# A change to a kernel

A Trainium2 kernel in Tile for eight cores. Each change is traced through the code before it is run; then its result is given, and at the end why.

## The inputs

From the reference program:

~~~python
D_MODEL = 1024
BATCH = 1
SEQ = 2048
DEPTH = 1
CHUNK = 64
HEAD_DIM = 64
N_HEADS_A = 8
N_HEADS_B = 8
D_A = N_HEADS_A * HEAD_DIM
D_B = N_HEADS_B * HEAD_DIM
D_MIX = D_A + D_B
N_LEFT_CHUNKS = 8
BAND_CHUNKS = N_LEFT_CHUNKS + 1
REL_CLIP = 128
Q_BLOCK = 128
D_FF = 2816
CONV_WIDTH = 3
LN_EPS = 1e-5
DEEPNORM_ALPHA = (2.0 * DEPTH) ** 0.25
DEEPNORM_BETA = (8.0 * DEPTH) ** -0.25
PROJ_COLS = 3 * D_A + N_HEADS_A + 3 * D_B
SPLITS = (D_A, 2 * D_A, 3 * D_A, 3 * D_A + N_HEADS_A,
          3 * D_A + N_HEADS_A + D_B, 3 * D_A + N_HEADS_A + 2 * D_B)
kernel_name = "hymba_style_fox_chunkband_convffn_deepnorm"
_drawn_inputs = setup_float32
def setup_float32(seed: int = 0) -> dict:
    key = jax.random.key(0)
    ks = jax.random.split(key, 16)
    f32 = jnp.float32
    x = jax.random.normal(ks[0], (BATCH, SEQ, D_MODEL), f32)
    col_scale = np.ones((PROJ_COLS,), np.float32)
    col_scale[2 * D_A:3 * D_A] = DEEPNORM_BETA
    col_scale[SPLITS[5]:] = DEEPNORM_BETA
    w_in = jax.random.normal(ks[1], (DEPTH, D_MODEL, PROJ_COLS), f32) * (D_MODEL ** -0.5) * jnp.asarray(col_scale)
    b_forget = jax.random.uniform(ks[2], (DEPTH, N_HEADS_A), f32, 2.0, 5.0)
    rel_bias = jax.random.normal(ks[3], (DEPTH, N_HEADS_B, 2 * REL_CLIP + 1), f32) * 0.5
    w_out = jax.random.normal(ks[4], (DEPTH, D_MIX, D_MODEL), f32) * (D_MIX ** -0.5) * DEEPNORM_BETA
    ln1_g = 1.0 + 0.05 * jax.random.normal(ks[5], (DEPTH, D_MODEL), f32)
    ln1_b = 0.02 * jax.random.normal(ks[6], (DEPTH, D_MODEL), f32)
    w_up = jax.random.normal(ks[7], (DEPTH, D_MODEL, 2 * D_FF), f32) * (D_MODEL ** -0.5)
    conv_w = jax.random.normal(ks[8], (DEPTH, CONV_WIDTH, 2 * D_FF), f32) * (CONV_WIDTH ** -0.5)
    conv_b = 0.02 * jax.random.normal(ks[9], (DEPTH, 2 * D_FF), f32)
    w_down = jax.random.normal(ks[10], (DEPTH, D_FF, D_MODEL), f32) * (D_FF ** -0.5) * DEEPNORM_BETA
    ln2_g = 1.0 + 0.05 * jax.random.normal(ks[11], (DEPTH, D_MODEL), f32)
    ln2_b = 0.02 * jax.random.normal(ks[12], (DEPTH, D_MODEL), f32)
    return {"x": x, "w_in": w_in, "b_forget": b_forget, "rel_bias": rel_bias, "w_out": w_out,
            "ln1_g": ln1_g, "ln1_b": ln1_b, "w_up": w_up, "conv_w": conv_w, "conv_b": conv_b,
            "w_down": w_down, "ln2_g": ln2_g, "ln2_b": ln2_b}
def setup_float32(seed=0):
    import zlib
    import numpy as np
    out = dict(_drawn_inputs(seed))
    spreads = {}
    factors = {'rel_bias': 7.119, 'conv_b': 6.395, 'ln2_b': 2.892}
    for name, (base, spread) in spreads.items():
        noise = np.random.default_rng([zlib.crc32(name.encode()), seed]).standard_normal(out[name].shape)
        drawn = base * np.exp(spread * noise) if base else spread * noise
        out[name] = __import__('jax').numpy.asarray(drawn.astype(out[name].dtype))
    for name, factor in factors.items():
        out[name] = (out[name] * factor).astype(out[name].dtype)
    return out
def setup_inputs():
    return {k: jnp.asarray(v).astype(jnp.bfloat16) for k, v in setup_float32(0).items()}
~~~

## The kernel

This version passes the check below.

~~~python
import math
import numpy as np
import concourse.bass as bass
import concourse.tile as tile
from concourse import mybir
from concourse.kernels.custom_comms.mesh import tile_mesh_allgather_device
F32 = mybir.dt.float32
BF = mybir.dt.bfloat16
I32 = mybir.dt.int32
AF = mybir.ActivationFunctionType
OP = mybir.AluOpType
ALPHA = 2.0 ** 0.25
EPS = 1e-5
GROUPS = [list(range(8))]
N_PAIR = 22
EARLY = 15
AXES = ("core_a", "core_b", "hbm")
def input_shard_spec():
    return {
        "rel_bias": (None, AXES, None),
        "b_forget": (None, AXES),
    }
def kernel(tc, ins, outs):
    nc = tc.nc
    x = ins["x"][0]
    w_in = ins["w_in"][0]
    w_out = ins["w_out"][0]
    w_up = ins["w_up"][0]
    w_down = ins["w_down"][0]
    out = outs[0][0]
    pid = nc.partition_id()
    KB = 1024
    pools = []
    def pool(**kw):
        p = tc.tile_pool(**kw)
        pools.append(p)
        return p.__enter__()
    man = pool(name="man", bufs=1)
    cst = pool(name="cst", bufs=1)
    wk = pool(name="wk", bufs=2)
    ps = pool(name="ps", bufs=1, space=bass.MemoryType.PSUM)
    xT = man.tile([128, 8, 2064], BF, name="xT", offset=0)
    wd_a = man.tile([128, 16, 1024], BF, name="wd_a", offset=0)
    wd_b = man.tile([128, 6, 1024], BF, name="wd_b", offset=33 * KB)
    base = 45 * KB
    QA = man.tile([128, 2048], BF, name="QA", offset=base)
    KA = man.tile([128, 2048], BF, name="KA", offset=base + 4 * KB)
    QB = man.tile([128, 2048], BF, name="QB", offset=base + 8 * KB)
    KBt = man.tile([128, 2048], BF, name="KBt", offset=base + 12 * KB)
    V = man.tile([128, 16, 130], BF, name="V", offset=base + 16 * KB)
    base_p = base + 20 * KB + 256
    n_p = 2
    PAs = [man.tile([128, 16, 128], BF, name=f"PA{i}", offset=base_p + i * 5376) for i in range(n_p)]
    PBs = [man.tile([128, 5, 128], BF, name=f"PB{i}", offset=base_p + i * 5376 + 4096) for i in range(n_p)]
    n_late = N_PAIR - EARLY
    late_bytes = n_late * 4 * KB
    end_p = max(base_p + n_p * 5376, base + late_bytes)
    wu_late = [
        man.tile([128, 8, 2, 128], BF, name=f"wul{i}", offset=base + i * 4 * KB) for i in range(n_late)
    ]
    off = (end_p + 31) // 32 * 32
    wo = man.tile([128, 8, 1024], BF, name="wo", offset=off)
    every = man.tile([128, 8, 1024], BF, name="every", offset=off)
    off += 16 * KB
    wu_early = man.tile([128, 8, 2, EARLY * 128], BF, name="wue", offset=off)
    off += EARLY * 4 * KB
    wq = man.tile([128, 8, 128], BF, name="wq", offset=off)
    wk_ = man.tile([128, 8, 128], BF, name="wk_", offset=off + 2 * KB)
    wv = man.tile([128, 8, 129], BF, name="wv", offset=off + 4 * KB)
    rT = man.tile([128, 8, 130], F32, name="rT", offset=off)
    r2s = [man.tile([128, 1024], F32, name=f"r2f{b}", offset=off) for b in range(2)]
    off += 6176
    ident = cst.tile([128, 128], BF, name="ident")
    nc.gpsimd.memset(ident[:], 0.0)
    nc.gpsimd.affine_select(ident[:], ident[:], pattern=[[-1, 128]], compare_op=OP.not_equal, fill=1.0,
                            base=0, channel_multiplier=1)
    tri = cst.tile([128, 128], F32, name="tri")
    nc.gpsimd.memset(tri[:], 1.0)
    nc.gpsimd.affine_select(tri[:], tri[:], pattern=[[1, 128]], compare_op=OP.is_ge, fill=0.0,
                            base=0, channel_multiplier=-1)
    onesf = cst.tile([128, 128], F32, name="onesf")
    nc.gpsimd.memset(onesf[:], 1.0)
    ones_m = cst.tile([128, 128], BF, name="ones_m")
    nc.gpsimd.memset(ones_m[:], 1.0 / 1024.0)
    def wslice(c0, n, reg_mult):
        return w_in[:, bass.ds(pid * reg_mult + c0, n)].rearrange("(k p) c -> p k c", p=128)
    nc.scalar.dma_start(wq[:, :, 0:64], wslice(0, 64, 64))
    nc.scalar.dma_start(wk_[:, :, 0:64], wslice(512, 64, 64))
    nc.scalar.dma_start(wq[:, :, 64:128], wslice(1544, 64, 64))
    nc.scalar.dma_start(wk_[:, :, 64:128], wslice(2056, 64, 64))
    nc.scalar.dma_start(wv[:, :, 0:64], wslice(1024, 64, 64))
    nc.scalar.dma_start(wv[:, :, 64:128], wslice(2568, 64, 64))
    nc.scalar.dma_start(wv[:, :, 128:129], wslice(1536, 1, 1))
    nc.vector.memset(xT[:, :, 0:16], 0.0)
    for h in range(2):
        for kk in range(8):
            nc.sync.dma_start(xT[:, kk, 16 + h * 1024:16 + (h + 1) * 1024],
                              x[h * 1024:(h + 1) * 1024, kk * 128:(kk + 1) * 128], transpose=True)
    bfg = cst.tile([128, 1], BF, name="bfg")
    nc.gpsimd.dma_start(bfg[:], ins["b_forget"][0:1, 0:1].broadcast_to([128, 1]))
    rb_row = cst.tile([1, 384], BF, name="rb_row")
    nc.gpsimd.dma_start(rb_row[:, 0:257], ins["rel_bias"][0])
    nc.gpsimd.tensor_copy(rb_row[:, 257:384], rb_row[:, 256:257].broadcast_to([1, 127]))
    rb_dram = nc.dram_tensor("rb_dram", [1, 384], BF)
    nc.gpsimd.dma_start(rb_dram[:, :], rb_row[:])
    bt_raw = cst.tile([128, 256], BF, name="bt_raw")
    rb_skew = nc.dram_tensor("rb_skew", [128, 400], BF)
    nc.gpsimd.dma_start(rb_skew[:, 0:384], rb_dram[:, :].broadcast_to([128, 384]))
    toep = bass.AP(rb_skew[:, :].tensor, 128, [[399, 128], [1, 256]])
    nc.gpsimd.dma_start(bt_raw[:], toep)
    c_far = cst.tile([128, 1], BF, name="c_far")
    nc.gpsimd.dma_start(c_far[:], ins["rel_bias"][0, 0:1, 256:257].broadcast_to([128, 1]))
    BT = cst.tile([128, 256], F32, name="BT")
    nc.vector.tensor_scalar(BT[:], bt_raw[:], c_far[:], None, OP.subtract)
    nc.vector.memset(BT[64:128, 0:64], -30000.0)
    cwr = cst.tile([44, 4, 128], BF, name="cwr")
    nc.gpsimd.dma_start(cwr[:, 0:3, :], ins["conv_w"][0].rearrange("j (t c) -> t j c", c=128))
    nc.gpsimd.dma_start(cwr[:, 3, :], ins["conv_b"][0].rearrange("(t c) -> t c", c=128))
    lnr = cst.tile([8, 2, 128], BF, name="lnr")
    nc.gpsimd.dma_start(lnr[:, 0, :], ins["ln1_g"][0].rearrange("(t c) -> t c", c=128))
    nc.gpsimd.dma_start(lnr[:, 1, :], ins["ln1_b"][0].rearrange("(t c) -> t c", c=128))
    g2 = cst.tile([128, 1024], BF, name="g2")
    b2 = cst.tile([128, 1024], BF, name="b2")
    nc.gpsimd.dma_start(g2[:], ins["ln2_g"][0:1, :].broadcast_to([128, 1024]))
    nc.gpsimd.dma_start(b2[:], ins["ln2_b"][0:1, :].broadcast_to([128, 1024]))
    msk_np = np.ones((8, 128), np.float32)
    msk_np[0] = 0.0
    msk_t = nc.inline_tensor(msk_np, name="halo_mask")
    hmask = cst.tile([128, 1], F32, name="hmask")
    nc.gpsimd.dma_start(hmask[:], msk_t[bass.ds(pid, 1), :].rearrange("a p -> p a"))
    big = []
    def load(dst, src):
        i = nc.sync.dma_start(dst, src)
        if len(big) >= 2:
            tc.add_manual_dep(i.ins, big[-2].ins.name,
                              mybir.DependencyInfo(mybir.DependencyClass.Sync, mybir.DependencyReason.DATA),
                              reason="pace")
        big.append(i)
    def load_up(f):
        for vg in range(2):
            c0 = vg * 2816 + f * 128
            src = w_up[:, c0:c0 + (256 if f < EARLY - 1 else 128)].rearrange("(k p) c -> p k c", p=128)
            if f < EARLY:
                load(wu_early[:, :, vg, f * 128:f * 128 + (256 if f < EARLY - 1 else 128)], src)
            else:
                load(wu_late[f - EARLY][:, :, vg, :], src)
    def load_down(f):
        t = wd_a[:, f:f + 2, :] if f < 16 else wd_b[:, f - 16:f - 14, :]
        load(t, w_down[f * 128:(f + 2) * 128, :].rearrange("(k p) c -> p k c", p=128))
    def load_weights():
        for c in range(2):
            for hh in range(2):
                load(wo[hh * 64:(hh + 1) * 64, :, c * 512:(c + 1) * 512],
                     w_out[hh * 512:(hh + 1) * 512, c * 512:(c + 1) * 512].rearrange("(r p) c -> p r c", p=64))
        for f in range(0, EARLY, 2):
            load_up(f)
            load_down(f)
        for f in range(16, 22, 2):
            load_down(f)
    cw_ps = ps.tile([128, 4, 64], BF, tag="o", bufs=2, name="cw_ps")
    for j in range(4):
        nc.tensor.transpose(cw_ps[:, j, 0:44], cwr[:, j, :], ident[0:44, 0:44])
    ln_ps = ps.tile([128, 2, 64], BF, tag="o", bufs=2, name="ln_ps")
    for j in range(2):
        nc.tensor.transpose(ln_ps[:, j, 0:8], lnr[:, j, :], ident[0:8, 0:8])
    cw = cst.tile([128, 4, 44], F32, name="cw")
    nc.vector.tensor_copy(cw[:], cw_ps[:, :, 0:44])
    ln1 = cst.tile([128, 2, 8], F32, name="ln1")
    nc.vector.tensor_copy(ln1[:], ln_ps[:, :, 0:8])
    nc.vector.memset(V[:, :, 64:65], 1.0)
    nc.vector.memset(V[:, :, 129:130], 1.0)
    nc.vector.memset(QB[0:64, :], 0.0)
    nc.vector.memset(QA[64:96, :], 1.0)
    nc.vector.memset(KA[64:96, :], 1.0)
    Fz = cst.tile([128, 16], F32, name="Fz")
    lf = cst.tile([128, 16], F32, name="lf")
    incl = cst.tile([128, 16], F32, name="incl")
    excl = cst.tile([128, 16], F32, name="excl")
    bff = cst.tile([128, 1], F32, name="bff")
    nc.vector.tensor_copy(bff[:], bfg[:])
    ones8 = cst.tile([128, 8], F32, name="ones8")
    nc.vector.memset(ones8[:], 1.0)
    cum3 = cst.tile([128, 2, 3, 8], BF, name="cum3")
    def proj(h):
        s_q = [ps.tile([128, 512], F32, tag="s", bufs=4, name=f"pq{h}{c}") for c in range(2)]
        s_k = [ps.tile([128, 512], F32, tag="s", bufs=4, name=f"pk{h}{c}") for c in range(2)]
        v_d = ps.tile([128, 2, 512], F32, tag="d", bufs=1, name=f"pvd{h}")
        v_o = ps.tile([128, 512], F32, tag="o", bufs=2, name=f"pvo{h}")
        def vdst(t):
            if t < 6:
                return v_d[:, t // 3, (t % 3) * 129:(t % 3) * 129 + 129]
            return v_o[:, (t - 6) * 129:(t - 6) * 129 + 129]
        for kk in range(8):
            for c in range(2):
                t0 = 16 + h * 1024 + c * 512
                nc.tensor.matmul(s_q[c][:], wq[:, kk, :], xT[:, kk, t0:t0 + 512], start=kk == 0, stop=kk == 7)
                nc.tensor.matmul(s_k[c][:], wk_[:, kk, :], xT[:, kk, t0:t0 + 512], start=kk == 0, stop=kk == 7)
            for t in range(8):
                t0 = 16 + h * 1024 + t * 128
                first_in_bank = t in (0, 3, 6)
                nc.tensor.matmul(vdst(t), xT[:, kk, t0:t0 + 128], wv[:, kk, :],
                                 start=(kk == 0 and first_in_bank), stop=kk == 7, skip_group_check=True)
        for c in range(2):
            cs = slice(h * 1024 + c * 512, h * 1024 + (c + 1) * 512)
            nc.scalar.activation(QA[0:64, cs], s_q[c][0:64, :], AF.Copy, scale=0.125)
            nc.vector.tensor_scalar(QB[64:128, cs], s_q[c][64:128, :], 0.125, None, OP.mult)
            nc.scalar.copy(KA[0:64, cs], s_k[c][0:64, :])
            nc.vector.tensor_copy(KBt[:, cs], s_k[c][:])
        for g in range(3):
            n = 3 if g < 2 else 2
            src = v_d[:, g, 0:387] if g < 2 else v_o[:, 0:258]
            src = src.rearrange("p (t c) -> p t c", c=129)
            t0 = h * 8 + g * 3
            for a in range(2):
                nc.vector.tensor_copy(V[:, t0:t0 + n, a * 65:a * 65 + 64], src[:, :, a * 64:a * 64 + 64])
            nc.vector.tensor_scalar(Fz[:, t0:t0 + n], src[:, :, 128], bff[:], None, OP.add)
    def cum_chain(h):
        hs = slice(h * 8, h * 8 + 8)
        ab = wk.tile([128, 8], F32, name="ab")
        nc.scalar.activation(ab[:], Fz[:, hs], AF.Abs)
        ex = wk.tile([128, 8], F32, name="ex")
        nc.scalar.activation(ex[:], ab[:], AF.Exp, scale=-1.0)
        lg = wk.tile([128, 8], F32, name="lg")
        nc.scalar.activation(lg[:], ex[:], AF.Ln, bias=1.0)
        nc.vector.scalar_tensor_tensor(lf[:, hs], Fz[:, hs], 0.0, lg[:], OP.min, OP.subtract)
        init = 0.0 if h == 0 else incl[:, 7:8]
        nc.vector.tensor_tensor_scan(incl[:, hs], ones8[:], lf[:, hs], init, OP.mult, OP.add)
        nc.vector.tensor_tensor(excl[:, hs], incl[:, hs], lf[:, hs], OP.subtract)
        c_ps = ps.tile([128, 8], F32, tag="o", bufs=2, name=f"c_ps{h}")
        nc.tensor.matmul(c_ps[:], tri[:], lf[:, hs], start=True, stop=False)
        nc.tensor.matmul(c_ps[:], onesf[:], excl[:, hs], start=False, stop=True)
        r0 = wk.tile([128, 8], F32, name="r0")
        nc.vector.tensor_copy(r0[:], c_ps[:])
        nc.vector.tensor_copy(cum3[:, h, 0, :], r0[:])
        r1 = wk.tile([128, 8], F32, name="r1")
        nc.vector.tensor_tensor(r1[:], r0[:], cum3[:, h, 0, :], OP.subtract)
        nc.vector.tensor_copy(cum3[:, h, 1, :], r1[:])
        r2 = wk.tile([128, 8], F32, name="r2")
        nc.vector.tensor_tensor(r2[:], r1[:], cum3[:, h, 1, :], OP.subtract)
        nc.vector.tensor_copy(cum3[:, h, 2, :], r2[:])
        t_ps = ps.tile([24, 128], BF, tag="o", bufs=2, name=f"t_ps{h}")
        nc.tensor.transpose(t_ps[:], cum3[:, h, :, :].rearrange("p a b -> p (a b)"), ident[:])
        cpos = wk.tile([24, 128], BF, name="cpos")
        cneg = wk.tile([24, 128], BF, name="cneg")
        nc.vector.tensor_copy(cpos[:], t_ps[:])
        nc.vector.tensor_scalar(cneg[:], t_ps[:], -1.0, None, OP.mult)
        for j in range(3):
            for dst, src, row in ((QA, cpos, 64 + j), (KA, cneg, 67 + j)):
                nc.gpsimd.dma_start(
                    dst[row:row + 1, h * 1024:(h + 1) * 1024].rearrange("o (t q) -> o t q", q=128),
                    src[j * 8:(j + 1) * 8, :])
    proj(0)
    cum_chain(0)
    proj(1)
    cum_chain(1)
    load_weights()
    xres = cst.tile([128, 8, 2, 130], BF, name="xres")
    for b in range(2):
        nc.vector.tensor_copy(xres[:, :, b, :], xT[:, :, bass.ds(pid * 128 + (b * 1024 + 14), 130)])
    ys = [cst.tile([128, 8, 130], BF, name=f"ys{b}") for b in range(2)]
    yr = [cst.tile([128, 8, 130], BF, name=f"yr{b}") for b in range(2)]
    nc.vector.memset(ys[0][:, 0, 0:2], 0.0)
    def attention(qt):
        q = slice(qt * 128, (qt + 1) * 128)
        PA = PAs[qt % n_p]
        PB = PBs[qt % n_p]
        for g in range(0, qt + 1, 4):
            n = min(4, qt + 1 - g)
            s = ps.tile([128, 512], F32, tag="s", bufs=4, name="sA")
            for i in range(n):
                kt = g + i
                nc.tensor.matmul(s[:, i * 128:(i + 1) * 128], KA[0:70, kt * 128:(kt + 1) * 128], QA[0:70, q],
                                 start=True, stop=True)
            nc.scalar.activation(PA[:, g:g + n, :].rearrange("p a b -> p (a b)"), s[:, 0:n * 128], AF.Exp)
        nc.gpsimd.affine_select(PA[:, qt, :], PA[:, qt, :], pattern=[[1, 128]], compare_op=OP.is_ge, fill=0.0,
                                base=0, channel_multiplier=-1)
        kts = [qt - i for i in range(5) if qt - i >= 0]
        s = ps.tile([128, 512], F32, tag="s", bufs=4, name="sB")
        near = kts[:2]
        for i, kt in enumerate(near):
            nc.tensor.matmul(s[:, i * 128:(i + 1) * 128], KBt[:, kt * 128:(kt + 1) * 128], QB[:, q],
                             start=True, stop=True)
        nn = len(near) * 128
        nc.vector.tensor_tensor(s[:, 0:nn], s[:, 0:nn], BT[:, 0:nn], OP.add)
        nc.scalar.activation(PB[:, 0:len(near), :].rearrange("p a b -> p (a b)"), s[:, 0:nn], AF.Exp)
        far = kts[2:]
        if far:
            s2 = ps.tile([128, 512], F32, tag="s", bufs=4, name="sB2")
            for i, kt in enumerate(far):
                nc.tensor.matmul(s2[:, i * 128:(i + 1) * 128], KBt[:, kt * 128:(kt + 1) * 128], QB[:, q],
                                 start=True, stop=True)
            nc.scalar.activation(PB[:, 2:2 + len(far), :].rearrange("p a b -> p (a b)"), s2[:, 0:len(far) * 128], AF.Exp)
        if len(kts) == 5:
            nc.gpsimd.memset(PB[0:64, 4, 64:128], 0.0)
        o = ps.tile([128, 2, 128], F32, tag="o", bufs=2, name="o")
        for kt in range(qt + 1):
            nc.tensor.matmul(o[:, 0, 0:65], PA[:, kt, :], V[:, kt, 0:65], start=kt == 0, stop=kt == qt)
        for i, kt in enumerate(kts):
            nc.tensor.matmul(o[:, 1, 0:65], PB[:, i, :], V[:, kt, 65:130], start=i == 0, stop=i == len(kts) - 1)
        rec = wk.tile([128, 2, 1], F32, name="rec")
        nc.vector.reciprocal(rec[:], o[:, :, 64:65])
        y = wk.tile([128, 2, 64], BF, name="y")
        nc.vector.tensor_tensor(y[:], o[:, :, 0:64], rec[:].broadcast_to([128, 2, 64]), OP.mult)
        yt = ps.tile([128, 128], BF, tag="o", bufs=2, name="yt")
        nc.tensor.transpose(yt[:], y[:].rearrange("p a b -> p (a b)"), ident[:])
        b, S = divmod(qt, 8)
        nc.vector.tensor_copy(ys[b][:, S, 2:130], yt[:])
        if qt < 15:
            b1, S1 = divmod(qt + 1, 8)
            nc.vector.tensor_copy(ys[b1][:, S1, 0:2], yt[:, 126:128])
    def exchange(b):
        with tc.collective(replica_groups=GROUPS, shared_outs=[yr[b][:]], sems=1) as cc:
            (recv,) = cc.sems
            inc = cc.remote_dma_broadcast_einops(yr[b][:], ys[b][:], remote_sem=recv,
                                                 rearrange="R p S f -> S p R f")
            cc.wait_inc(recv, inc, acquire=[yr[b][:]])
    def rsqrt(dst, v, shape):
        sh = wk.tile(shape, I32, name=f"rs_i{shape[1]}", bufs=1)
        nc.vector.tensor_scalar(sh[:], v.bitcast(I32), 1, None, OP.logical_shift_right)
        yi = wk.tile(shape, I32, name=f"rs_y{shape[1]}", bufs=1)
        nc.vector.tensor_scalar(yi[:], sh[:], -1.0, float(0x5F3759DF), OP.mult, OP.add)
        cur = yi[:].bitcast(F32)
        for it in range(3):
            a = wk.tile(shape, F32, name=f"rs_a{shape[1]}", bufs=1)
            nc.vector.tensor_tensor(a[:], cur, cur, OP.mult)
            nc.vector.scalar_tensor_tensor(a[:], a[:], -0.5, v, OP.mult, OP.mult)
            nxt = dst if it == 2 else wk.tile(shape, F32, name=f"rs_n{shape[1]}{it}", bufs=1)[:]
            nc.vector.scalar_tensor_tensor(nxt, a[:], 1.5, cur, OP.add, OP.mult)
            cur = nxt
    x1T = [cst.tile([128, 8, 130], BF, name=f"x1T{b}") for b in range(2)]
    x1k = [cst.tile([128, 1024], BF, name=f"x1k{b}") for b in range(2)]
    def outproj_ln(b):
        rbf = wk.tile([128, 8, 130], BF, tag="rbf", name="rbf", bufs=1)
        for g in range(3):
            n = 3 if g < 2 else 2
            op = ps.tile([128, 3, 130], F32, tag="o", bufs=2, name="op")
            for i in range(n):
                m = g * 3 + i
                for R in range(8):
                    nc.tensor.matmul(op[:, i, :], wo[:, R, m * 128:(m + 1) * 128], yr[b][:, R, :],
                                     start=R == 0, stop=R == 7)
            nc.vector.scalar_tensor_tensor(rT[:, g * 3:g * 3 + n, :], xres[:, g * 3:g * 3 + n, b, :], ALPHA,
                                           op[:, 0:n, :], OP.mult, OP.add)
            nc.scalar.copy(rbf[:, g * 3:g * 3 + n, :], rT[:, g * 3:g * 3 + n, :])
        mean = ps.tile([128, 130], F32, tag="o", bufs=2, name="mean")
        for m in range(8):
            nc.tensor.matmul(mean[:], ones_m[:], rbf[:, m, :], start=m == 0, stop=m == 7)
        sq = wk.tile([128, 8, 130], BF, tag="rbf", name="sq", bufs=1)
        nc.vector.tensor_tensor(rT[:], rT[:], mean[:].unsqueeze(1).broadcast_to([128, 8, 130]), OP.subtract)
        nc.scalar.activation(sq[:], rT[:], AF.Square)
        var = ps.tile([128, 130], F32, tag="o", bufs=2, name="var")
        for m in range(8):
            nc.tensor.matmul(var[:], ones_m[:], sq[:, m, :], start=m == 0, stop=m == 7)
        ve = wk.tile([128, 130], F32, name="ve", bufs=1)
        nc.vector.tensor_scalar(ve[:], var[:], EPS, None, OP.add)
        rstd = wk.tile([128, 130], F32, name="rstd", bufs=1)
        rsqrt(rstd[:], ve[:], [128, 130])
        nc.vector.tensor_tensor(rT[:], rT[:], rstd[:].unsqueeze(1).broadcast_to([128, 8, 130]), OP.mult)
        for m in range(8):
            if m % 2:
                nc.vector.tensor_scalar(x1T[b][:, m, :], rT[:, m, :], ln1[:, 0, m:m + 1], ln1[:, 1, m:m + 1],
                                        OP.mult, OP.add)
            else:
                nc.scalar.activation(x1T[b][:, m, :], rT[:, m, :], AF.Identity, scale=ln1[:, 0, m:m + 1],
                                     bias=ln1[:, 1, m:m + 1])
        if b == 0:
            nc.vector.tensor_scalar(x1T[b][:, :, 0:2], x1T[b][:, :, 0:2], hmask[:], None, OP.mult)
        xp = ps.tile([128, 1024], BF, tag="o", bufs=2, name="xp")
        for m in range(8):
            nc.tensor.transpose(xp[:, m * 128:(m + 1) * 128], x1T[b][:, m, 2:130], ident[:])
        nc.vector.tensor_copy(x1k[b][:], xp[:])
    def wup_tile(kk, vg, f):
        if f < EARLY:
            return wu_early[:, kk, vg, f * 128:(f + 1) * 128]
        return wu_late[f - EARLY][:, kk, vg, :]
    def wdn_tile(f, n):
        t = wd_a[:, f, :] if f < 16 else wd_b[:, f - 16, :]
        return t[:, n * 512:(n + 1) * 512]
    def load_late():
        for f in range(EARLY, N_PAIR):
            load_up(f)
    LAG = 3
    def ffn(b):
        acc = ps.tile([128, 2, 512], F32, tag="d", bufs=1, name=f"acc{b}")
        hs = {}
        def up(f):
            u = ps.tile([128, 2, 130], F32, tag="s", bufs=4, name="u")
            for vg in range(2):
                for kk in range(8):
                    nc.tensor.matmul(u[:, vg, :], wup_tile(kk, vg, f), x1T[b][:, kk, :], start=kk == 0, stop=kk == 7)
            t = wk.tile([128, 2, 128], F32, name="cv", bufs=3)
            for vg in range(2):
                ch = vg * 22 + f
                nc.scalar.activation(t[:, vg, :], u[:, vg, 2:130], AF.Identity, scale=cw[:, 2, ch:ch + 1],
                                     bias=cw[:, 3, ch:ch + 1])
                nc.vector.scalar_tensor_tensor(t[:, vg, :], u[:, vg, 1:129], cw[:, 1, ch:ch + 1], t[:, vg, :],
                                               OP.mult, OP.add)
                nc.vector.scalar_tensor_tensor(t[:, vg, :], u[:, vg, 0:128], cw[:, 0, ch:ch + 1], t[:, vg, :],
                                               OP.mult, OP.add)
            ge = wk.tile([128, 128], F32, name="ge", bufs=3)
            nc.scalar.activation(ge[:], t[:, 1, :], AF.Gelu_apprx_tanh)
            h = wk.tile([128, 128], BF, name="h", bufs=6)
            nc.vector.tensor_tensor(h[:], t[:, 0, :], ge[:], OP.mult)
            hs[f] = h
        def down(f):
            for n in range(2):
                nc.tensor.matmul(acc[:, n, :], hs[f][:], wdn_tile(f, n), start=f == 0, stop=f == N_PAIR - 1)
        for f in range(N_PAIR):
            up(f)
            if f >= LAG:
                down(f - LAG)
        for f in range(N_PAIR - LAG, N_PAIR):
            down(f)
        r2 = r2s[b]
        st = wk.tile([128, 2, 6], F32, name="st")
        for n in range(2):
            nc.vector.scalar_tensor_tensor(r2[:, n * 512:(n + 1) * 512], x1k[b][:, n * 512:(n + 1) * 512], ALPHA,
                                           acc[:, n, :], OP.mult, OP.add)
            nc.vector.bn_stats(st[:, n, :], r2[:, n * 512:(n + 1) * 512])
        mv = wk.tile([128, 2], F32, name="mv")
        nc.vector.bn_aggr(mv[:], st[:].rearrange("p a b -> p (a b)"))
        ve = wk.tile([128, 1], F32, name="ve2")
        nc.vector.tensor_scalar(ve[:], mv[:, 1:2], EPS, None, OP.add)
        rstd = wk.tile([128, 1], F32, name="rstd2")
        rsqrt(rstd[:], ve[:], [128, 1])
        ot = wk.tile([128, 1024], BF, name="ot", bufs=1)
        nc.vector.scalar_tensor_tensor(r2[:], r2[:], mv[:, 0:1], g2[:], OP.subtract, OP.mult)
        nc.vector.scalar_tensor_tensor(ot[:], r2[:], rstd[:], b2[:], OP.mult, OP.add)
        tile_mesh_allgather_device(tc, every[:], ot[:], "R p f -> S p R f", replica_groups=GROUPS)
        nc.sync.dma_start(out[b * 1024:(b + 1) * 1024, :].rearrange("(r p) f -> p r f", p=128), every[:])
    for qt in range(8):
        attention(qt)
    exchange(0)
    for qt in range(8, 16):
        attention(qt)
    exchange(1)
    load_late()
    outproj_ln(0)
    ffn(0)
    outproj_ln(1)
    ffn(1)
    for p in reversed(pools):
        p.__exit__(None, None, None)
~~~

## The check

Each version is built for the chip and then run in the instruction-level simulator with its race detector on. The run must end, and the outputs must be finite and agree with the reference within bounds. A version can fail by a data race, a semaphore race, a deadlock, NaN or inf, wrong values, a read of memory that it has not written, or a refusal by the build. The simulator fills memory that was never written with NaN and refuses most reads of bytes that still belong to an earlier tile. Tile gives a tile its slot at its first write; tiles of one tag take their slots in the order in which the code first writes them, while other ready work may be reordered; a deadlock over slots is found when the kernel is built.

## Change 1, to the kernel above

~~~diff
--- before.py
+++ after.py
@@ -13,7 +13,7 @@
 EPS = 1e-5
 GROUPS = [list(range(8))]
 N_PAIR = 22
-EARLY = 15
+EARLY = 12
 AXES = ("core_a", "core_b", "hbm")
 def input_shard_spec():
     return {
@@ -43,15 +43,17 @@
     wd_a = man.tile([128, 16, 1024], BF, name="wd_a", offset=0)
     wd_b = man.tile([128, 6, 1024], BF, name="wd_b", offset=33 * KB)
     base = 45 * KB
-    QA = man.tile([128, 2048], BF, name="QA", offset=base)
-    KA = man.tile([128, 2048], BF, name="KA", offset=base + 4 * KB)
-    QB = man.tile([128, 2048], BF, name="QB", offset=base + 8 * KB)
-    KBt = man.tile([128, 2048], BF, name="KBt", offset=base + 12 * KB)
-    V = man.tile([128, 16, 130], BF, name="V", offset=base + 16 * KB)
+    QAs = [man.tile([128, 512], BF, name=f"QA{i}", offset=base + i * KB) for i in range(4)]
+    KAs = [man.tile([128, 512], BF, name=f"KA{i}", offset=base + (4 + i) * KB) for i in range(4)]
+    QBs = [man.tile([128, 512], BF, name=f"QB{i}", offset=base + (8 + i) * KB) for i in range(4)]
+    KBs = [man.tile([128, 512], BF, name=f"KB{i}", offset=base + (12 + i) * KB) for i in range(4)]
+    Vs = [man.tile([128, 4, 130], BF, name=f"V{i}", offset=base + 16 * KB + i * 1056) for i in range(4)]
     base_p = base + 20 * KB + 256
-    n_p = 2
+    n_p = 4
     PAs = [man.tile([128, 16, 128], BF, name=f"PA{i}", offset=base_p + i * 5376) for i in range(n_p)]
     PBs = [man.tile([128, 5, 128], BF, name=f"PB{i}", offset=base_p + i * 5376 + 4096) for i in range(n_p)]
+    def tl(t4, i):
+        return t4[i // 4][:, (i % 4) * 128:(i % 4) * 128 + 128]
     n_late = N_PAIR - EARLY
     late_bytes = n_late * 4 * KB
     end_p = max(base_p + n_p * 5376, base + late_bytes)
@@ -139,23 +141,28 @@
     def load_up(f):
         for vg in range(2):
             c0 = vg * 2816 + f * 128
-            src = w_up[:, c0:c0 + (256 if f < EARLY - 1 else 128)].rearrange("(k p) c -> p k c", p=128)
+            src = w_up[:, c0:c0 + (256 if f < EARLY else 128)].rearrange("(k p) c -> p k c", p=128)
             if f < EARLY:
-                load(wu_early[:, :, vg, f * 128:f * 128 + (256 if f < EARLY - 1 else 128)], src)
+                load(wu_early[:, :, vg, f * 128:f * 128 + (256 if f < EARLY else 128)], src)
             else:
                 load(wu_late[f - EARLY][:, :, vg, :], src)
     def load_down(f):
         t = wd_a[:, f:f + 2, :] if f < 16 else wd_b[:, f - 16:f - 14, :]
         load(t, w_down[f * 128:(f + 2) * 128, :].rearrange("(k p) c -> p k c", p=128))
-    def load_weights():
+    def load_first():
         for c in range(2):
             for hh in range(2):
                 load(wo[hh * 64:(hh + 1) * 64, :, c * 512:(c + 1) * 512],
                      w_out[hh * 512:(hh + 1) * 512, c * 512:(c + 1) * 512].rearrange("(r p) c -> p r c", p=64))
-        for f in range(0, EARLY, 2):
+        for f in range(0, 8, 2):
+            load_up(f)
+    def load_second():
+        for f in range(0, 8, 2):
+            load_down(f)
+        for f in range(8, EARLY, 2):
             load_up(f)
             load_down(f)
-        for f in range(16, 22, 2):
+        for f in range(12, N_PAIR, 2):
             load_down(f)
     cw_ps = ps.tile([128, 4, 64], BF, tag="o", bufs=2, name="cw_ps")
     for j in range(4):
@@ -167,53 +174,78 @@
     nc.vector.tensor_copy(cw[:], cw_ps[:, :, 0:44])
     ln1 = cst.tile([128, 2, 8], F32, name="ln1")
     nc.vector.tensor_copy(ln1[:], ln_ps[:, :, 0:8])
-    nc.vector.memset(V[:, :, 64:65], 1.0)
-    nc.vector.memset(V[:, :, 129:130], 1.0)
-    nc.vector.memset(QB[0:64, :], 0.0)
-    nc.vector.memset(QA[64:96, :], 1.0)
-    nc.vector.memset(KA[64:96, :], 1.0)
+    for i in range(4):
+        nc.gpsimd.memset(Vs[i][:, :, 64:65], 1.0)
+        nc.gpsimd.memset(Vs[i][:, :, 129:130], 1.0)
+        nc.gpsimd.memset(QBs[i][0:64, :], 0.0)
     Fz = cst.tile([128, 16], F32, name="Fz")
     lf = cst.tile([128, 16], F32, name="lf")
     incl = cst.tile([128, 16], F32, name="incl")
     excl = cst.tile([128, 16], F32, name="excl")
     bff = cst.tile([128, 1], F32, name="bff")
     nc.vector.tensor_copy(bff[:], bfg[:])
+    fq = cst.tile([128, 2, 70, 8], BF, name="fq")
+    nc.vector.memset(fq[:, 0, :, :], 0.0)
+    nc.vector.memset(fq[:, 0, 67:70, :], 1.0)
+    nc.vector.memset(fq[:, 1, :, :], 0.0)
+    nc.vector.memset(fq[:, 1, 64:67, :], -1.0)
+    nident = cst.tile([128, 128], BF, name="nident")
+    nc.vector.tensor_scalar(nident[:], ident[:], -1.0, None, OP.mult)
     ones8 = cst.tile([128, 8], F32, name="ones8")
     nc.vector.memset(ones8[:], 1.0)
-    cum3 = cst.tile([128, 2, 3, 8], BF, name="cum3")
-    def proj(h):
-        s_q = [ps.tile([128, 512], F32, tag="s", bufs=4, name=f"pq{h}{c}") for c in range(2)]
-        s_k = [ps.tile([128, 512], F32, tag="s", bufs=4, name=f"pk{h}{c}") for c in range(2)]
-        v_d = ps.tile([128, 2, 512], F32, tag="d", bufs=1, name=f"pvd{h}")
-        v_o = ps.tile([128, 512], F32, tag="o", bufs=2, name=f"pvo{h}")
-        def vdst(t):
-            if t < 6:
-                return v_d[:, t // 3, (t % 3) * 129:(t % 3) * 129 + 129]
-            return v_o[:, (t - 6) * 129:(t - 6) * 129 + 129]
+    def qk_mm(i, kk, dq, dk):
+        t0 = 16 + i * 512
+        nc.tensor.matmul(dq[:], wq[:, kk, :], xT[:, kk, t0:t0 + 512], start=kk == 0, stop=kk == 7)
+        nc.tensor.matmul(dk[:], wk_[:, kk, :], xT[:, kk, t0:t0 + 512], start=kk == 0, stop=kk == 7)
+    def v_mm(t, kk, dst, first):
+        t0 = 16 + t * 128
+        nc.tensor.matmul(dst, xT[:, kk, t0:t0 + 128], wv[:, kk, :], start=(kk == 0 and first), stop=kk == 7,
+                         skip_group_check=True)
+    def qk_out(i, dq, dk):
+        nc.scalar.activation(QAs[i][0:64, :], dq[0:64, :], AF.Copy, scale=0.125)
+        nc.vector.tensor_scalar(QBs[i][64:128, :], dq[64:128, :], 0.125, None, OP.mult)
+        nc.scalar.copy(KAs[i][0:64, :], dk[0:64, :])
+        nc.vector.tensor_copy(KBs[i][:], dk[:])
+    def v_out(t0, n, bank):
+        src = bank[:, 0:n * 129].rearrange("p (t c) -> p t c", c=129)
+        i, u = divmod(t0, 4)
+        m = min(n, 4 - u)
+        if m < n:
+            v_out_part(t0 + m, n - m, src[:, m:n, :])
+        v_out_part(t0, m, src[:, 0:m, :])
+    def v_out_part(t0, n, src):
+        i, u = divmod(t0, 4)
+        for a in range(2):
+            nc.vector.tensor_copy(Vs[i][:, u:u + n, a * 65:a * 65 + 64], src[:, :, a * 64:a * 64 + 64])
+        nc.vector.tensor_scalar(Fz[:, t0:t0 + n], src[:, :, 128], bff[:], None, OP.add)
+    def proj_first():
+        s_q = [ps.tile([128, 512], F32, tag="s", bufs=4, name=f"pq{c}") for c in range(2)]
+        s_k = [ps.tile([128, 512], F32, tag="s", bufs=4, name=f"pk{c}") for c in range(2)]
+        v_d = [ps.tile([128, 512], F32, tag="d", bufs=2, name=f"pv{c}") for c in range(2)]
+        v_d.append(ps.tile([128, 512], F32, tag="o", bufs=2, name="pv2"))
         for kk in range(8):
             for c in range(2):
-                t0 = 16 + h * 1024 + c * 512
-                nc.tensor.matmul(s_q[c][:], wq[:, kk, :], xT[:, kk, t0:t0 + 512], start=kk == 0, stop=kk == 7)
-                nc.tensor.matmul(s_k[c][:], wk_[:, kk, :], xT[:, kk, t0:t0 + 512], start=kk == 0, stop=kk == 7)
+                qk_mm(c, kk, s_q[c], s_k[c])
             for t in range(8):
-                t0 = 16 + h * 1024 + t * 128
-                first_in_bank = t in (0, 3, 6)
-                nc.tensor.matmul(vdst(t), xT[:, kk, t0:t0 + 128], wv[:, kk, :],
-                                 start=(kk == 0 and first_in_bank), stop=kk == 7, skip_group_check=True)
+                v_mm(t, kk, v_d[t // 3][:, (t % 3) * 129:(t % 3) * 129 + 129], t % 3 == 0)
+        for g in range(3):
+            v_out(g * 3, 3 if g < 2 else 2, v_d[g])
         for c in range(2):
-            cs = slice(h * 1024 + c * 512, h * 1024 + (c + 1) * 512)
-            nc.scalar.activation(QA[0:64, cs], s_q[c][0:64, :], AF.Copy, scale=0.125)
-            nc.vector.tensor_scalar(QB[64:128, cs], s_q[c][64:128, :], 0.125, None, OP.mult)
-            nc.scalar.copy(KA[0:64, cs], s_k[c][0:64, :])
-            nc.vector.tensor_copy(KBt[:, cs], s_k[c][:])
-        for g in range(3):
-            n = 3 if g < 2 else 2
-            src = v_d[:, g, 0:387] if g < 2 else v_o[:, 0:258]
-            src = src.rearrange("p (t c) -> p t c", c=129)
-            t0 = h * 8 + g * 3
-            for a in range(2):
-                nc.vector.tensor_copy(V[:, t0:t0 + n, a * 65:a * 65 + 64], src[:, :, a * 64:a * 64 + 64])
-            nc.vector.tensor_scalar(Fz[:, t0:t0 + n], src[:, :, 128], bff[:], None, OP.add)
+            qk_out(c, s_q[c], s_k[c])
+    def proj_quarter(i):
+        dq = ps.tile([128, 512], F32, tag="d", bufs=2, name=f"pq{i}")
+        dk = ps.tile([128, 512], F32, tag="d", bufs=2, name=f"pk{i}")
+        for kk in range(8):
+            qk_mm(i, kk, dq, dk)
+        qk_out(i, dq, dk)
+        v0 = ps.tile([128, 512], F32, tag="d", bufs=2, name=f"pva{i}")
+        v1 = ps.tile([128, 512], F32, tag="d", bufs=2, name=f"pvb{i}")
+        for kk in range(8):
+            for t in range(4):
+                dst = v0[:, t * 129:t * 129 + 129] if t < 3 else v1[:, 0:129]
+                v_mm(4 * i + t, kk, dst, t % 3 == 0)
+        v_out(4 * i, 3, v0)
+        v_out(4 * i + 3, 1, v1)
     def cum_chain(h):
         hs = slice(h * 8, h * 8 + 8)
         ab = wk.tile([128, 8], F32, name="ab")
@@ -231,37 +263,35 @@
         nc.tensor.matmul(c_ps[:], onesf[:], excl[:, hs], start=False, stop=True)
         r0 = wk.tile([128, 8], F32, name="r0")
         nc.vector.tensor_copy(r0[:], c_ps[:])
-        nc.vector.tensor_copy(cum3[:, h, 0, :], r0[:])
+        nc.vector.tensor_copy(fq[:, 0, 64, :], r0[:])
         r1 = wk.tile([128, 8], F32, name="r1")
-        nc.vector.tensor_tensor(r1[:], r0[:], cum3[:, h, 0, :], OP.subtract)
-        nc.vector.tensor_copy(cum3[:, h, 1, :], r1[:])
+        nc.vector.tensor_tensor(r1[:], r0[:], fq[:, 0, 64, :], OP.subtract)
+        nc.vector.tensor_copy(fq[:, 0, 65, :], r1[:])
         r2 = wk.tile([128, 8], F32, name="r2")
-        nc.vector.tensor_tensor(r2[:], r1[:], cum3[:, h, 1, :], OP.subtract)
-        nc.vector.tensor_copy(cum3[:, h, 2, :], r2[:])
-        t_ps = ps.tile([24, 128], BF, tag="o", bufs=2, name=f"t_ps{h}")
-        nc.tensor.transpose(t_ps[:], cum3[:, h, :, :].rearrange("p a b -> p (a b)"), ident[:])
-        cpos = wk.tile([24, 128], BF, name="cpos")
-        cneg = wk.tile([24, 128], BF, name="cneg")
-        nc.vector.tensor_copy(cpos[:], t_ps[:])
-        nc.vector.tensor_scalar(cneg[:], t_ps[:], -1.0, None, OP.mult)
-        for j in range(3):
-            for dst, src, row in ((QA, cpos, 64 + j), (KA, cneg, 67 + j)):
-                nc.gpsimd.dma_start(
-                    dst[row:row + 1, h * 1024:(h + 1) * 1024].rearrange("o (t q) -> o t q", q=128),
-                    src[j * 8:(j + 1) * 8, :])
-    proj(0)
-    cum_chain(0)
-    proj(1)
-    cum_chain(1)
-    load_weights()
+        nc.vector.tensor_tensor(r2[:], r1[:], fq[:, 0, 65, :], OP.subtract)
+        nc.vector.tensor_copy(fq[:, 0, 66, :], r2[:])
+        nc.gpsimd.tensor_copy(fq[:, 1, 67:70, :], fq[:, 0, 64:67, :])
+        for c in range(2):
+            i = 2 * h + c
+            for a, dst, idn in ((0, QAs[i], ident), (1, KAs[i], nident)):
+                aug = ps.tile([128, 512], F32, tag="o", bufs=2, name=f"aug{i}{a}")
+                for t in range(4):
+                    nc.tensor.matmul(aug[0:70, t * 128:(t + 1) * 128], fq[:, a, :, c * 4 + t], idn[:],
+                                     start=True, stop=True)
+                if a == 0:
+                    nc.vector.tensor_copy(dst[64:70, :], aug[64:70, :])
+                else:
+                    nc.scalar.copy(dst[64:70, :], aug[64:70, :])
     xres = cst.tile([128, 8, 2, 130], BF, name="xres")
-    for b in range(2):
-        nc.vector.tensor_copy(xres[:, :, b, :], xT[:, :, bass.ds(pid * 128 + (b * 1024 + 14), 130)])
+    def take_residual(b):
+        nc.gpsimd.tensor_copy(xres[:, :, b, :], xT[:, :, bass.ds(pid * 128 + (b * 1024 + 14), 130)])
     ys = [cst.tile([128, 8, 130], BF, name=f"ys{b}") for b in range(2)]
     yr = [cst.tile([128, 8, 130], BF, name=f"yr{b}") for b in range(2)]
     nc.vector.memset(ys[0][:, 0, 0:2], 0.0)
+    recs = [cst.tile([128, 8, 2], F32, name=f"recs{b}") for b in range(2)]
     def attention(qt):
-        q = slice(qt * 128, (qt + 1) * 128)
+        qa = tl(QAs, qt)
+        qb = tl(QBs, qt)
         PA = PAs[qt % n_p]
         PB = PBs[qt % n_p]
         for g in range(0, qt + 1, 4):
@@ -269,7 +299,7 @@
             s = ps.tile([128, 512], F32, tag="s", bufs=4, name="sA")
             for i in range(n):
                 kt = g + i
-                nc.tensor.matmul(s[:, i * 128:(i + 1) * 128], KA[0:70, kt * 128:(kt + 1) * 128], QA[0:70, q],
+                nc.tensor.matmul(s[:, i * 128:(i + 1) * 128], tl(KAs, kt)[0:70, :], qa[0:70, :],
                                  start=True, stop=True)
             nc.scalar.activation(PA[:, g:g + n, :].rearrange("p a b -> p (a b)"), s[:, 0:n * 128], AF.Exp)
         nc.gpsimd.affine_select(PA[:, qt, :], PA[:, qt, :], pattern=[[1, 128]], compare_op=OP.is_ge, fill=0.0,
@@ -278,7 +308,7 @@
         s = ps.tile([128, 512], F32, tag="s", bufs=4, name="sB")
         near = kts[:2]
         for i, kt in enumerate(near):
-            nc.tensor.matmul(s[:, i * 128:(i + 1) * 128], KBt[:, kt * 128:(kt + 1) * 128], QB[:, q],
+            nc.tensor.matmul(s[:, i * 128:(i + 1) * 128], tl(KBs, kt), qb,
                              start=True, stop=True)
         nn = len(near) * 128
         nc.vector.tensor_tensor(s[:, 0:nn], s[:, 0:nn], BT[:, 0:nn], OP.add)
@@ -287,23 +317,23 @@
         if far:
             s2 = ps.tile([128, 512], F32, tag="s", bufs=4, name="sB2")
             for i, kt in enumerate(far):
-                nc.tensor.matmul(s2[:, i * 128:(i + 1) * 128], KBt[:, kt * 128:(kt + 1) * 128], QB[:, q],
+                nc.tensor.matmul(s2[:, i * 128:(i + 1) * 128], tl(KBs, kt), qb,
                                  start=True, stop=True)
             nc.scalar.activation(PB[:, 2:2 + len(far), :].rearrange("p a b -> p (a b)"), s2[:, 0:len(far) * 128], AF.Exp)
         if len(kts) == 5:
             nc.gpsimd.memset(PB[0:64, 4, 64:128], 0.0)
         o = ps.tile([128, 2, 128], F32, tag="o", bufs=2, name="o")
         for kt in range(qt + 1):
-            nc.tensor.matmul(o[:, 0, 0:65], PA[:, kt, :], V[:, kt, 0:65], start=kt == 0, stop=kt == qt)
+            nc.tensor.matmul(o[:, 0, 0:65], PA[:, kt, :], Vs[kt // 4][:, kt % 4, 0:65], start=kt == 0, stop=kt == qt)
         for i, kt in enumerate(kts):
-            nc.tensor.matmul(o[:, 1, 0:65], PB[:, i, :], V[:, kt, 65:130], start=i == 0, stop=i == len(kts) - 1)
-        rec = wk.tile([128, 2, 1], F32, name="rec")
-        nc.vector.reciprocal(rec[:], o[:, :, 64:65])
+            nc.tensor.matmul(o[:, 1, 0:65], PB[:, i, :], Vs[kt // 4][:, kt % 4, 65:130], start=i == 0, stop=i == len(kts) - 1)
+        b, S = divmod(qt, 8)
+        rec = recs[b][:, S, :].unsqueeze(2)
+        nc.vector.reciprocal(rec, o[:, :, 64:65])
         y = wk.tile([128, 2, 64], BF, name="y")
-        nc.vector.tensor_tensor(y[:], o[:, :, 0:64], rec[:].broadcast_to([128, 2, 64]), OP.mult)
+        nc.vector.tensor_tensor(y[:], o[:, :, 0:64], rec.broadcast_to([128, 2, 64]), OP.mult)
         yt = ps.tile([128, 128], BF, tag="o", bufs=2, name="yt")
         nc.tensor.transpose(yt[:], y[:].rearrange("p a b -> p (a b)"), ident[:])
-        b, S = divmod(qt, 8)
         nc.vector.tensor_copy(ys[b][:, S, 2:130], yt[:])
         if qt < 15:
             b1, S1 = divmod(qt + 1, 8)
@@ -381,7 +411,7 @@
             load_up(f)
     LAG = 3
     def ffn(b):
-        acc = ps.tile([128, 2, 512], F32, tag="d", bufs=1, name=f"acc{b}")
+        acc = [ps.tile([128, 512], F32, tag="d", bufs=2, name=f"acc{b}{n}") for n in range(2)]
         hs = {}
         def up(f):
             u = ps.tile([128, 2, 130], F32, tag="s", bufs=4, name="u")
@@ -404,8 +434,10 @@
             hs[f] = h
         def down(f):
             for n in range(2):
-                nc.tensor.matmul(acc[:, n, :], hs[f][:], wdn_tile(f, n), start=f == 0, stop=f == N_PAIR - 1)
+                nc.tensor.matmul(acc[n][:], hs[f][:], wdn_tile(f, n), start=f == 0, stop=f == N_PAIR - 1)
         for f in range(N_PAIR):
+            if b == 0 and f == 11:
+                outproj_ln(1)
             up(f)
             if f >= LAG:
                 down(f - LAG)
@@ -415,7 +447,7 @@
         st = wk.tile([128, 2, 6], F32, name="st")
         for n in range(2):
             nc.vector.scalar_tensor_tensor(r2[:, n * 512:(n + 1) * 512], x1k[b][:, n * 512:(n + 1) * 512], ALPHA,
-                                           acc[:, n, :], OP.mult, OP.add)
+                                           acc[n][:], OP.mult, OP.add)
             nc.vector.bn_stats(st[:, n, :], r2[:, n * 512:(n + 1) * 512])
         mv = wk.tile([128, 2], F32, name="mv")
         nc.vector.bn_aggr(mv[:], st[:].rearrange("p a b -> p (a b)"))
@@ -428,16 +460,26 @@
         nc.vector.scalar_tensor_tensor(ot[:], r2[:], rstd[:], b2[:], OP.mult, OP.add)
         tile_mesh_allgather_device(tc, every[:], ot[:], "R p f -> S p R f", replica_groups=GROUPS)
         nc.sync.dma_start(out[b * 1024:(b + 1) * 1024, :].rearrange("(r p) f -> p r f", p=128), every[:])
+    proj_first()
+    cum_chain(0)
+    load_first()
     for qt in range(8):
         attention(qt)
+    take_residual(0)
+    proj_quarter(2)
+    proj_quarter(3)
+    cum_chain(1)
+    take_residual(1)
+    load_second()
     exchange(0)
-    for qt in range(8, 16):
+    for qt in range(8, 13):
+        attention(qt)
+    outproj_ln(0)
+    for qt in range(13, 16):
         attention(qt)
     exchange(1)
     load_late()
-    outproj_ln(0)
     ffn(0)
-    outproj_ln(1)
     ffn(1)
     for p in reversed(pools):
         p.__exit__(None, None, None)
~~~

### Trace

1. Hunks in order.
- `EARLY = 12`: alters the split between `wu_early` and `wu_late`, and all offsets after them.
- Q, K and V become four tiles each (512 columns; V has 4x130). `n_p = 4`. Helper `tl` is added.
- `load_up` widths change. `load_weights` is split into `load_first` and `load_second`.
- The memsets move to `nc.gpsimd`, and the QA/KA row memsets go. New `fq` [128,2,70,8] and `nident`. `cum3` goes.
- Projection is split into `proj_first` (tags s, d, o) and `proj_quarter` (tag d, now two one-bank slots).
- `cum_chain` replaces the transpose and row DMAs by matmuls into `aug` (tag o) and copies of rows 64:70.
- `take_residual` copies on GpSimd. `recs` replaces `rec`. `acc` becomes two tiles.
- `outproj_ln(1)` moves inside `ffn(0)` at f == 11, `outproj_ln(0)` goes between attention 12 and 13, and the main order is rewritten.

2. Fixed offsets. base = 46080. Q, K, QB and KB each fill 4 KiB, ending at base + 16384. `Vs[i]` needs 4*130*2 = 1040 bytes at stride 1056; the last ends at base + 16384 + 3168 + 1040 = base + 20592, below base_p = base + 20736 = 66816. Four P pairs end at 66816 + 21504 = 88320. The late weights are 10*4096 = 40960, ending at 87040, so end_p = 88320, a multiple of 32. wo ends at 104704, `wu_early` at 153856, and wq/wk_/wv at 160032. xT ends at 33024, below wd_b at 33792, and wd_b ends at 46080 = base. No unintended overlap.

3. SBUF total. The old man end was 161568, so man shrinks by 1536. Is the total near the limit? cst in bytes: constants and biases through `hmask` 9568, `cw`, `ln1`, the four scan tiles, `bff` and `ones8` 1088, `fq` 2240, `nident` 256, `xres` 4160, `ys` and `yr` 8320, `recs` 128, `x1T` 4160, `x1k` 4096: 34016. wk: cum tiles 384, y 512, rbf 2080, ve and rstd 1088, five wide rsqrt tiles 2720, cv 3072, ge 1536, h 1536, small ones 480, ot 2048: 15456. The sum is 160032 + 34016 + 15456 = 209504. The Trainium skill's SBUF page gives about 208 KiB usable, so about 3,300 bytes remain. Growth over the passing version is about 416 bytes. Any scratch inside the allgather helper is not printed.

4. PSUM. s takes 4 banks, d 2 and o 2: eight. `acc` [128,512] F32 is one bank. This fits.

5. Loads. `load_up(10)` takes columns 1280:1536, exactly 12*128. `load_first` covers f = 0, 2, 4, 6; `load_second` covers 8 and 10; `load_late` covers 12..21 one by one into `wu_late[0..9]`, width 128. Down: 0..6, then 8 and 10, then 12..20, where 20 gives `wd_b[:, 4:6, :]`. All 22 blocks exist.

6. `proj_first`. First writes take s slots for pq0, pk0, pq1, pk1, d slots for pv0 and pv1, and an o slot for pv2 after `cw_ps` is copied out. Could a `start` destroy a neighbour? At kk = 0, t = 0, 3, 6 start their banks; t = 1 carries no start, finds clear bits and overwrites. From kk = 1 on nothing starts. By the PSUM page's zero-region rule that gives correct sums.

7. `v_out`. g = 0: t0 = 0, n = 3, m = 3. g = 1: t0 = 3, u = 3, m = 1; `v_out_part(4, 2, src[:, 1:3, :])` goes to `Vs[1]` 0:2, and part(3, 1) to `Vs[0]` 3. g = 2: t0 = 6, u = 2, m = 2. Together they cover tiles 0..7, and Fz gets each column once.

8. `proj_quarter(2)`. pq2 and pk2 take both d slots once pv0 and pv1 are read. `qk_out` reads them, and only after that line are pva and pvb written. No wait runs backwards. t = 3 has `t % 3 == 0`, so `v1` gets its own start. The last columns are 16 + 3*512 + 512 = 2064, the end of xT.

9. The `aug` rows. lhsT is `fq[:, a, :, c * 4 + t]`, shape [128,70] with an element step of 8, and rhs is `idn` [128,128], so aug[r, q] = ±fq[q, r]. For a = 0, rows 64..66 hold the three parts of the cumulative sum and 67..69 hold 1. For a = 1, rows 64..66 are -1 times -1 = 1, and rows 67..69 are the negated parts, copied by `nc.gpsimd.tensor_copy(fq[:, 1, 67:70, :], fq[:, 0, 64:67, :])`. The score term is cum_q - cum_k, as before. Each value is one bf16 times ±1, exact in both copies. Tile index 8h + 4c + t agrees with i = 2h + c.

10. Does anything unwritten enter? `fq` is memset whole before use, so the contraction sees no NaN. The matmul reads `[0:70]` of QA and KA: 0:64 from `qk_out`, 64:70 from aug. The removed row memset leaves 70:96 unwritten, yet nobody reads those rows. QB rows 0:64 come from the gpsimd memset, 64:128 from `qk_out`. V columns 64 and 129 come from the memsets. Reusing `fq` for h = 1 is a write after the h = 0 matmul reads, which the tile tracking orders.

11. Operand legality. Both GpSimd tensor copies use SBUF only; aug is read by VectorE and ScalarE, with dst and source both starting at partition 64. `take_residual` uses a `pid` slice on GpSimd, where `msk_t[bass.ds(pid, 1), :]` already uses pid in a DMA. Its largest index is 896 + 1038 + 130 = 2064, in bounds. `rec` is [128,2,1] against `o[:, :, 64:65]` [128,2,1], broadcast to 64.

12. xT against wd_a. The last xT readers are `proj_quarter(3)` and `take_residual(1)`, both written before `load_second`. wd_a waits for that release, and the readers need nothing from those loads. wo and `wu_early` 0..7 touch fresh bytes, so `load_first` cannot block.

13. rT against wq/wk_/wv. `outproj_ln(0)` follows `proj_quarter(3)`, so its first rT write waits on finished readers. r2s[0] shares the bytes and waits for rT's last use, now at f == 11 inside `ffn(0)`, ahead of the r2 lines. `every` waits for wo, whose last reads are also in `outproj_ln(1)`. Neither needs a later step.

14. Is there a slot cycle through tag o? `op` of `outproj_ln(0)` needs `yr[0]`; that needs `exchange(0)`, which needs `ys[0]` from attention 0..7, all earlier. Attention 13's `o` queues behind it and `exchange(1)` behind that. No core's exchange 0 needs exchange 1. Inside `ffn(0)`, `outproj_ln(1)` uses tag o only, while u holds s and acc holds both d slots. `yr[1]` comes from the earlier `exchange(1)`. `acc1` waits for `acc0` to be read.

15. Late weights. wul0..9 cover Q, K, V and P bytes up to base + 40960; their last readers are in attention 15, before `load_late`. `ffn(0)` begins at f = 0 with early weights, and f = 12 waits for wul0. P slots: qt = 4 returns to `PAs[0]` and waits on attention 0's matmuls.

16. Transposing DMAs happen only on the x loads at the start. The first exchange comes after projections that consumed them, so the hang of transposes beside remote writes is not reachable on this core. A peer's write into `yr[0]` needs this core's readiness through `tc.collective`, whose body is not printed; its call is unchanged.

17. Weighing. No fault was found. The riskiest new access is the read of QA/KA rows 64:70 built by the identity matmuls, closed by the whole-tile memsets of `fq` plus `dst[64:70, :]` copies. Smaller doubts are the roughly 3,300 spare bytes and the GpSimd copy with a register offset. The forecast is that the check passes.

Verdict before the run: it passes the check (chance of passing: 87 in 100).

### Result

The version passed the check.

## Why change 1 passed

A near version read memory that it had not written, or went out of bounds:

~~~text
concourse.bass_interp.WorkerFailure: Worker process crashed during simulation: 1 (exit code 1), 2 (exit code 1), 3 (exit code 1), 4 (exit code 1), 5 (exit code 1), 6 (exit code 1), 7 (exit code 1), 8 (exit code 1)
Worker 1 raised RuntimeError: Attempt to read data for sbuf tensor wd_a_114 (id: 7) accessed memory that's potentially conflicting with
- xT_113 (line 42, id: 6)
(The other workers' errors are in this exception's `raised`, and on stderr.)
~~~

From that version to this one:

~~~diff
--- before.py
+++ after.py
@@ -142,7 +142,7 @@
         for vg in range(2):
             c0 = vg * 2816 + f * 128
-            src = w_up[:, c0:c0 + (256 if f < EARLY - 1 else 128)].rearrange("(k p) c -> p k c", p=128)
+            src = w_up[:, c0:c0 + (256 if f < EARLY else 128)].rearrange("(k p) c -> p k c", p=128)
             if f < EARLY:
-                load(wu_early[:, :, vg, f * 128:f * 128 + (256 if f < EARLY - 1 else 128)], src)
+                load(wu_early[:, :, vg, f * 128:f * 128 + (256 if f < EARLY else 128)], src)
             else:
                 load(wu_late[f - EARLY][:, :, vg, :], src)
@@ -150,13 +150,18 @@
         t = wd_a[:, f:f + 2, :] if f < 16 else wd_b[:, f - 16:f - 14, :]
         load(t, w_down[f * 128:(f + 2) * 128, :].rearrange("(k p) c -> p k c", p=128))
-    def load_weights():
+    def load_first():
         for c in range(2):
             for hh in range(2):
                 load(wo[hh * 64:(hh + 1) * 64, :, c * 512:(c + 1) * 512],
                      w_out[hh * 512:(hh + 1) * 512, c * 512:(c + 1) * 512].rearrange("(r p) c -> p r c", p=64))
-        for f in range(0, EARLY, 2):
+        for f in range(0, 8, 2):
+            load_up(f)
+    def load_second():
+        for f in range(0, 8, 2):
+            load_down(f)
+        for f in range(8, EARLY, 2):
             load_up(f)
             load_down(f)
-        for f in range(16, 22, 2):
+        for f in range(12, N_PAIR, 2):
             load_down(f)
     cw_ps = ps.tile([128, 4, 64], BF, tag="o", bufs=2, name="cw_ps")
@@ -458,5 +463,5 @@
     proj_first()
     cum_chain(0)
-    load_weights()
+    load_first()
     for qt in range(8):
         attention(qt)
@@ -466,4 +471,5 @@
     cum_chain(1)
     take_residual(1)
+    load_second()
     exchange(0)
     for qt in range(8, 13):
~~~

Shrinking `EARLY` from 15 to 12 could most easily have left `w_down` blocks unloaded. In the original kernel `for f in range(0, EARLY, 2)` reached `load_down(14)`, and a separate loop began at 16, so `wd_a` was complete. With 12, the first loop stops at `load_down(10)`.

The near version kept `for f in range(16, 22, 2)`, so `load_down(12)` and `load_down(14)` never ran. Slices 12 to 15 of `wd_a` are bytes 24576 to 32767, inside the 33024 bytes of `xT`. `down(12)` would read them while they still belonged to `xT`. The message names this pair, a read of `wd_a` conflicting with `xT`; that slice 12 is the one met is likely, since it gives no index.

This version has `for f in range(12, N_PAIR, 2)`, giving 12, 14, 16, 18 and 20. With 0, 2, 4, 6 and then 8, 10, all 22 slices are written before `down` reads them. The deciding rule, that most reads of bytes still owned by an earlier tile are refused, comes from the message and the stated check.

Moving the down loads into `load_second` could not by itself have cured it: without the new range, slices 12 to 15 of `wd_a` still have no writer. That arrangement alone, without the new range, is not run.

On a chip. No chip run of this version is shown, and a pass in the simulator leaves that open.

The trace in hindsight. The forecast was right. Step 5 decided it, by listing "12..20" and closing with "All 22 blocks exist"; step 12 added the order against `xT`. One number is false. Step 3: "Growth over the passing version is about 416 bytes". With 32-byte padding, the fixed area falls by 1536, `cst` gains 2240 + 256 + 128 - 96 = 2528, and `wk` loses 1024 for `cpos` and `cneg` and 64 for `rec`. The total falls by 96. The sum of 209504 recounts correctly. The pass settles for the checker the space doubt and the GpSimd copy with a register offset. Steps 3 and 16 rested partly on helper bodies not printed. Step 16 also drew too much from the order of the code: `exchange(0)` depends on attention 0 to 7, which need only the first half of `xT`, so its place after `proj_quarter(2)` and `proj_quarter(3)` does not by itself hold it behind the transposes of the second half.

To carry over. When a constant that bounds a load loop is lowered, list every block index the loops now load and compare it with those the consumer reads, above all where a second loop starts at a fixed number and the tile overlays an older one.
